# A change to a kernel

A Trainium2 kernel in raw Bass. Each change is traced through the code before it is run; then its result is given, and at the end why.

## The inputs

From the reference program:

~~~python
D_MODEL = 1024
BATCH = 1
SEQ = 512
DEPTH = 1
N_META = 16
SSM_WIDTH = 1024
SSM_GROUP = 16
SSM_GROUPS = SSM_WIDTH // SSM_GROUP
SSM_STATE = 64
DT_MIN = 1e-3
DT_MAX = 1e-1
HGRN_WIDTH = 1024
HGRN_HEAD_DIM = 128
HGRN_HEADS = HGRN_WIDTH // HGRN_HEAD_DIM
HGRN_CHUNK = 16
D_FF = 2816
CONV_WIDTH = 3
EPS = 1e-6
IN_COLS = SSM_WIDTH + 4 * HGRN_WIDTH + 2 * D_MODEL
GRID_W = 64
N_MEM = 256
HEAD_DIM = 64
NA_HEADS = 6
NA_WIDTH = NA_HEADS * HEAD_DIM
NA_WIN_ROWS = 8
NA_WIN_COLS = 16
RW_HEADS = 6
RW_WIDTH = RW_HEADS * HEAD_DIM
DECAY_LORA = 64
AAA_LORA = 64
GATE_LORA = 128
MEM_HEADS = 4
MEM_WIDTH = MEM_HEADS * HEAD_DIM
N_BRANCH = 3
N_EXPERTS = 16
EC_CAPACITY = 2
EXPERT_FF = 2 * D_MODEL
RMS_EPS = 1e-6
GN_EPS = 64e-5
IN_WIDTHS = (NA_WIDTH, NA_WIDTH, NA_WIDTH, RW_WIDTH, RW_WIDTH, RW_WIDTH, DECAY_LORA, AAA_LORA, GATE_LORA, MEM_WIDTH, D_MODEL, D_MODEL, D_MODEL)
D_IN = sum(IN_WIDTHS)
_drawn_inputs = setup_inputs
def setup_inputs(seed=0):
    out = dict(first_inputs(seed))
    for name, value in second_inputs(seed + 1).items():
        if name != "x":
            out[name + "_2"] = value
    return out
def setup_inputs(seed=0):
    import zlib
    import numpy as np
    out = dict(_drawn_inputs(seed))
    spreads = {}
    factors = {'ssm_lambda_re': 64.0,
     'ssm_b_re': 3.042,
     'ssm_b_im': 3.367,
     'ssm_c_re': 3.165,
     'ssm_c_im': 3.294,
     'hgrn_norm_g': 4.797,
     'ffn_norm_g': 2.764,
     'conv_b': 4.631,
     'norm_mix_g_2': 3.333,
     'norm_mem_g_2': 8.0,
     'na_rpb_2': 32.689,
     'rw_mu_w_2': 25.702,
     'rw_w2_2': 2.913,
     'rw_a0_2': 3.421,
     'rw_k_k_2': 55.52,
     'rw_k_a_2': 5.349,
     'rw_ln_g_2': 44.136,
     'rw_ln_b_2': 58.128,
     'norm_ffn_g_2': 11.905,
     'norm_final_g_2': 7.766}
    for name, (base, spread) in spreads.items():
        noise = np.random.default_rng([zlib.crc32(name.encode()), seed]).standard_normal(out[name].shape)
        drawn = base * np.exp(spread * noise) if base else spread * noise
        out[name] = jnp.asarray(drawn.astype(out[name].dtype))
    for name, factor in factors.items():
        out[name] = (out[name] * factor).astype(out[name].dtype)
    return out
~~~

## The kernel

This version passes the check below. Parts that the changes do not touch are left out, as marked.

~~~python
from contextlib import ExitStack
import itertools
import numpy as np
import concourse.bass as bass
from concourse import mybir
P = 128
ALU = mybir.AluOpType
ACT = mybir.ActivationFunctionType
F32 = mybir.dt.float32
X = mybir.AxisListType.X
D_MODEL = 1024
KT = D_MODEL // P
# ... lines 13 to 258 left out
def conv_gated_ffn(nc, stage, x_dram, x_high, x_low, sq_sum, w, w_high, w_low, w_up_dram, conv_w_dram, conv_b_dram, w_down_dram,
                   out_dram):
    K, T = x_dram.shape
    TO = out_dram.shape[1]
    first = T - TO
# ... lines 264 to 269 left out
    with ExitStack() as ctx:
# ... lines 271 to 312 left out
        with nc.Block() as block:
            @block.sync
            def _(sp):
                for n in range(2, items):
# ... lines 317 to 323 left out
                    else:
# ... lines 325 to 327 left out
                        if half == 1:
# ... lines 329 to 332 left out
                            sp.dma_start(res_of(m), x_dram[m * P:(m + 1) * P, first:]).then_inc(res_loaded[m % 2], 16)
            @block.tensor
            def _(pe):
# ... lines 336 to 355 left out
                for n in range(FT, items):
# ... lines 357 to 364 left out
                    for i in range(PIECE_K):
# ... lines 366 to 369 left out
                        done = three_passes(nc, prod[:, m % 2, 0, 0, 0:TO], high[:, columns], low[:, columns],
                                            a_high[:, k, first:], a_low[:, k, first:], k == 0, k == FT - 1)
# ... lines 372 to 496 left out
def in_and_s5_weights(nc, stage, x_dram, gain_dram, w_dram, lam_dram, b_dram, c_dram, d_dram, eye_dram, ident_dram, ident,
# ... lines 498 to 500 left out
    with ExitStack() as ctx:
# ... lines 502 to 568 left out
        with nc.Block() as block:
# ... lines 570 to 655 left out
            def _(act):
# ... lines 657 to 670 left out
                def store(n):
                    act.wait_ge(out_ready, n + 1)
                    to = u_dram[n * P:(n + 1) * P, :] if n < KT else p_dram[(n - KT) * P:(n - KT + 1) * P, :]
                    act.dma_start(to, out[:, n % 2]).then_inc(stored[n % 2], 16)
# ... lines 675 to 692 left out
                def load_toep(j, i):
                    first = 7 - j
                    act.dma_start(toep[16 * j:16 * j + 16, i, :, first:, :].rearrange("h g t m -> h g (t m)"),
                                  taps[32 * i:32 * i + 16, :, :, 0:CHUNK - first, :].rearrange(
# ... lines 697 to 712 left out
                for n in range(IN_TILES):
# ... lines 714 to 724 left out
                    if n >= 1:
                        store(n - 1)
# ... lines 727 to 731 left out
                store(IN_TILES - 1)
# ... lines 733 to 1114 left out
def hgrn2(nc, stage, p_dram, first_f, lb, gain_dram, ident_dram, mask_dram, out_dram, x_high, x_low, x_scale, w_dram, w, w_high, w_low,
# ... lines 1116 to 1126 left out
    with ExitStack() as ctx:
# ... lines 1128 to 1139 left out
        before = sb("before", [P, 2, HCHUNKS])
# ... lines 1141 to 1228 left out
        with nc.Block() as block:
# ... lines 1230 to 1273 left out
            def _(act):
# ... lines 1275 to 1286 left out
                def exponentials(h, first=False):
# ... lines 1288 to 1294 left out
                    if first:
# ... lines 1296 to 1535 left out
            def _(pe):
# ... lines 1537 to 1567 left out
                def output(n):
# ... lines 1569 to 1574 left out
                    first = states_before(n) - 1
# ... lines 1576 to 1579 left out
                    for j in range(count):
# ... lines 1581 to 1583 left out
                        else:
                            pe.wait_ge(state_ready, first + j + 1)
                            state = states[:, (first + j) % RING]
# ... lines 1587 to 1595 left out
                def gate_products(first, last):
                    for at in range(first, last):
# ... lines 1598 to 1627 left out
HEAD_DIM = 64
# ... lines 1629 to 1634 left out
N_MEM = 256
# ... lines 1636 to 1643 left out
def attentions(nc, stage, na_q, na_k, na_v, first_bias, ident, mem_q_dram, mem_kv_dram, bias_dram, y_rw, w_dram, x_high, x_low, w, w_high, w_low):
    T = SEQ
    QT = T // P
    CT = {"na": NA_WIDTH // P, "mem": MEM_WIDTH // P}
    pairs = [("na", c, t) for c in range(CT["na"]) for t in range(QT)] + [("mem", c, t) for c in range(CT["mem"])
# ... lines 1649 to 1651 left out
    v_tiles = [("na", t, j) for t in range(QT) for j in range(2)] + [("mem", 0, j) for j in range(2)]
    with ExitStack() as ctx:
        sb, ps, sem = opener(nc, ctx, stage)
        q = {"na": na_q, "mem": sb("mem_q", [P, CT["mem"], T])}
        k = {"na": na_k, "mem": sb("mem_k", [P, CT["mem"], KEYS])}
        v = {"na": na_v, "mem": sb("mem_v", [P, CT["mem"], KEYS])}
# ... lines 1658 to 1667 left out
        y = {"na": sb("y", [P, CT["na"], T]), "mem": sb("mem_y", [P, CT["mem"], T])}
        bank = ps("bank", [P, 8, 512])
        mem_loaded = sem("mem_loaded")
# ... lines 1671 to 1693 left out
        def grid(a, c, rows, first, columns):
            return a[:, c].rearrange("p (r w) -> p r w", r=GRID_ROWS)[:, rows, first:first + columns]
# ... lines 1696 to 1698 left out
        outs = [("na", c) for c in range(CT["na"])] + [("mem", c) for c in range(CT["mem"])]
        with nc.Block() as block:
            @block.sync
            def _(sp):
                sp.dma_start(v["mem"][:], mem_kv_dram[MEM_WIDTH:].rearrange("(c p) t -> p c t", p=P)).then_inc(mem_v_loaded, 16)
                for c in range(1, CT["na"]):
                    sp.dma_start(bias[c][:], bias_dram[:, 2 * c:2 * c + 2]).then_inc(bias_loaded[c], 16)
                for dst, src in ((q["mem"], mem_q_dram), (k["mem"], mem_kv_dram[0:MEM_WIDTH])):
                    sp.dma_start(dst[:], src.rearrange("(c p) t -> p c t", p=P)).then_inc(mem_loaded, 16)
# ... lines 1708 to 1711 left out
            def _(pe):
# ... lines 1713 to 1726 left out
                def scores(n):
                    kind, c, t = pairs[n]
                    if n == NA_U:
                        pe.wait_ge(mem_loaded, 32)
# ... lines 1731 to 1904 left out
RCHUNK = 32
# ... lines 1906 to 1929 left out
def front(nc, stage, h_dram, gains_dram, w_dram, par_dram, mu_l_dram, lora_dram, ident_dram, x_high, x_low, scale, ident, raw, raw_l, out,
# ... lines 1931 to 1934 left out
    with ExitStack() as ctx:
# ... lines 1936 to 2035 left out
        with nc.Block() as block:
# ... lines 2037 to 2166 left out
            def _(act):
# ... lines 2168 to 2186 left out
                def store(n):
                    m = n - RW_TILES
                    act.wait_ge(out_ready, n + 1)
                    act.dma_start(p_dram[m * P:(m + 1) * P, :], out[:, m % 2]).then_inc(stored[m % 2], 16)
# ... lines 2191 to 2258 left out
                for n in range(tiles):
# ... lines 2260 to 2272 left out
                    if n > RW_TILES:
                        store(n - 1)
# ... lines 2275 to 2280 left out
                store(tiles - 1)
# ... lines 2282 to 2284 left out
            def _(dve):
# ... lines 2286 to 2337 left out
                def x_tiles(first):
                    dve.wait_ge(scale_ready, 2)
                    for k in range(first, first + 4):
# ... lines 2341 to 2426 left out
                    if k_tile == 1:
                        split_w_low(0)
                    split_x_low(k_tile)
                split_w_low(1)
                nc.vector.memset(blocks[:], 0.0).then_inc(consts_ready, 1)
                nc.vector.memset(resets[:], 1.0).then_inc(consts_ready, 1)
                dve.wait_ge(consts_ready, 2)
                nc.vector.memset(blocks[0:64, 0:64], 1.0).then_inc(consts_ready, 1)
                nc.vector.memset(blocks[64:P, 64:P], 1.0).then_inc(consts_ready, 1)
                nc.vector.memset(eps[:], EPS).then_inc(consts_ready, 1)
                nc.vector.memset(resets[:, 0:T:RCHUNK], 0.0).then_inc(consts_ready, 1)
                dve.wait_ge(consts_ready, 6)
                for n in range(tiles):
                    if n == 0:
                        for k_tile in range(KT // 2):
                            add_squares(k_tile)
                    elif n == 1:
                        split_w_low(2)
                        for k_tile in range(KT // 2, KT):
                            add_squares(k_tile)
                    elif n == 2:
                        split_w_low(3)
                        means()
                        split_w_low(4)
                    elif n == 3:
                        for m in range(4):
                            finish(m)
                    else:
                        split_w_low(n + 1)
                    if n == FRONT_X:
                        dve.wait_ge(par_loaded, 48)
                        nc.vector.tensor_scalar(keep_mu[:], par[:, MU_R:W0], -1.0, 1.0, ALU.mult, ALU.add).then_inc(keeps_ready, 1)
                        nc.vector.tensor_scalar(keep_l[:], mu_l[:], -1.0, 1.0, ALU.mult, ALU.add).then_inc(keeps_ready, 1)
                        nc.vector.tensor_scalar(keep_k[:], par[:, K_A], -1.0, 1.0, ALU.mult, ALU.add).then_inc(keeps_ready, 1)
                    if FRONT_X <= n < FRONT_X + 2:
                        x_tiles(4 * (n - FRONT_X))
                    if n - 1 in FRONT_LOWER:
                        mask_lower(FRONT_LOWER.index(n - 1))
                    for d, i in preparing(n):
                        prepare(d, i)
                    if n >= 4:
                        finish(n)
BRANCH_K = (NA_WIDTH // P, MEM_WIDTH // P, RW_WIDTH // P)
SIDE_GATES = 3 * KT - FRONT_GATES
SIDE_FIRST = 12
# ... lines 2472 to 2480 stand in the diff
MEM_SLOTS = {group * len(GROUP_STEPS) + part + len(FIRST_STEPS): n for n, (group, part) in enumerate(
    ((3, 2), (3, 3), (4, 0), (4, 2), (4, 3), (5, 3), (6, 0)))}
MEM_HIGH, MEM_SQUARES, MEM_ADD, MEM_SUM, MEM_SCALE = (0, 1), (2, 3), 4, 5, 6
SWEEPS = (range(1, 10), range(10, 16), range(16, 22), range(22, RCHUNK - 1))
FIELD = HEAD_DIM + RCHUNK
RECORD = 3 * FIELD + 2 * HEAD_DIM
def rwkv7(nc, stage, ar, bh, kh, v, bonus, ends, lat_g, ident, par_dram, g2_dram, masks_dram, eyes_dram, tri_dram, x_high, x_low, scale,
          w_dram, mem_dram, mem_gain_dram, p_dram, kv_dram, mem, mem_high, mem_low, na_loads, w, w_high, w_low, flat, sweep):
    T = SEQ
    TM = N_MEM
    groups = [(d, i) for d in range(2) for i in range(T // P)]
    G = len(groups)
    heads_all = 2 * RW_X
    kv_tiles = range(SIDE_FIRST, SIDE_FIRST + MEM_TILES)
    with ExitStack() as ctx:
        sb, ps, sem = opener(nc, ctx, stage)
        par = sb("par", [P, RW_COLS, RW_X])
        g2 = sb("g2", [P, RW_WIDTH])
        blocks = sb("blocks", [P, P])
        ones = sb("ones", [P, P])
        masks = sb("masks", [P, 2, 3, RCHUNK])
        eye_head = sb("eye_head", [P, HEAD_DIM])
        eps = sb("eps", [P, 2])
        out = sb("out", [P, 2, T])
        mem_sq = sb("mem_sq", [P, KT // 2, TM])
        mem_gain = sb("mem_gain", [P, KT])
        y = sb("y", [P, RW_X, T])
        states = sb("states", [P, 2, heads_all, HEAD_DIM])
        rec = sb("rec", [P, 2, heads_all, RECORD])
        lower = sb("lower", [P, 2, 2, RW_X * (T // P), RCHUNK])
        bank = ps("bank", [P, 8, 512])
        sq = rec[:].rearrange("p g n f -> p (g n f)")[:, 0:RW_X * T].rearrange("p (x t) -> p x t", x=RW_X)
        flat_all = flat[:].rearrange("p r t -> p (r t)")
        mem_sums = flat_all[:, 0:2 * TM].rearrange("p (j t) -> p j t", j=2)
        mem_scale = flat_all[:, 2 * TM:3 * TM]
        TURN_BANK = (2, 5, 2)
        SCORE_BANK = 3
        FIRST_BANK = 5
        LOWER_BANK = (3, 6)
        SOLVE_BANK = 6
        END_BANK = 2
        STEP_BANK = 2
        INTER_BANK = 4
        GATE_BANK = (7, 2, 3)
        B_TOK, K_TOK, V_TOK = (slice(n * FIELD, n * FIELD + HEAD_DIM) for n in range(3))
        BR, KA, KR = (slice(n * FIELD + HEAD_DIM, (n + 1) * FIELD) for n in range(3))
        WW = slice(3 * FIELD, 3 * FIELD + HEAD_DIM)
        ZZ = slice(3 * FIELD + HEAD_DIM, RECORD)
        loaded = sem("loaded")
        masks_loaded = sem("masks_loaded")
# ... lines 2531 to 2537 left out
        mem_loaded = sem("mem_loaded")
# ... lines 2539 to 2584 left out
            return a.rearrange("p x (c t) -> p x c t", t=RCHUNK)
        def by_pair(a):
            return a.rearrange("p x (h n) -> p x h n", h=2)
        def ends_of(banks, first, n):
            return bank[:, banks, first:first + RW_X * n].rearrange("p c (x n) -> p x c n", x=RW_X)
        def place(s, d):
            chunk = s if d == 0 else RSTEPS - 1 - s
            i, c = divmod(chunk, P // RCHUNK)
            first = i * P + (c % 2) * HEAD_DIM
            return chunk, c // 2, slice(first, first + HEAD_DIM)
        def of_rows(d):
            return lower[:, d].rearrange("p e n t -> p (e n) t")
        of_matrix = flat[0:MATRICES].rearrange("p r t -> p (r t)")
        def state_count(s, d):
            return 2 * (s - 1) + d + 1
        def group_slot(g):
            return len(FIRST_STEPS) + len(GROUP_STEPS) * g
        def scan_slot(s, d):
            return group_slot(G) + 2 * (s - 1) + d
        def starting(slot):
            return [n for n in range(SIDE_TILES) if SIDE_UPTO[slot] <= KT * n < SIDE_UPTO[slot + 1]]
        def ended(slot):
            return [n for n in range(SIDE_TILES) if slot >= 0 and SIDE_UPTO[slot] < KT * (n + 1) <= SIDE_UPTO[slot + 1]]
        def w_row(n):
            if n in kv_tiles:
                return FRONT_TILES + n - SIDE_FIRST
            return FRONT_TILES - SIDE_GATES + (n if n < SIDE_FIRST else n - MEM_TILES)
        def stores_to(n):
            if n in kv_tiles:
                return kv_dram[(n - SIDE_FIRST) * P:(n - SIDE_FIRST + 1) * P, :], out[:, n % 2, 0:TM]
            at = w_row(n) - RW_TILES
            return p_dram[at * P:(at + 1) * P, :], out[:, n % 2]
        with nc.Block() as block:
            @block.sync
            def _(sp):
                def load_w(n):
                    if n > 2:
                        sp.wait_ge(w_ready, n - 2)
                    sp.dma_start(w[:, n % 2].rearrange("p k m -> p (k m)"), w_dram[w_row(n) * P:(w_row(n) + 1) * P, :]).then_inc(
                        w_loaded[n % 2], 16)
                def load_inverse(d):
                    sp.dma_start(of_rows(d), tri_by_rows(tri_dram, 2 * d + 1)).then_inc(inverse_loaded, 16)
                sp.dma_start(masks[:], masks_dram).then_inc(masks_loaded, 16)
                load_inverse(0)
                load_w(2)
# ... lines 2630 to 2637 stand in the diff
                    if n == 9:
                        sp.wait_ge(swept, SWEPT)
                        sp.dma_start(tri_by_matrix(tri_dram, 3), of_matrix).then_inc(flat_stored, 16)
                        sp.wait_ge(flat_stored, 16)
                        load_inverse(1)
                    if n == kv_tiles.stop + 1:
                        sp.wait_ge(side_made, kv_tiles.stop)
                        for dst, src in na_loads:
                            sp.dma_start(dst, src).then_inc(na_loaded, 16)
                sp.wait_ge(na_loaded, 16 * len(na_loads))
            @block.scalar
            def _(act):
                def split_w_high(n):
                    if n >= 2:
                        act.wait_ge(w_loaded[n % 2], 16 * (n // 2))
                        act.wait_ge(side_made, n - 1)
                    nc.scalar.copy(w_high[:, n % 2], w[:, n % 2]).then_inc(w_high_ready, 1)
                def store(n):
                    act.wait_ge(out_ready, n + 1)
                    to, made = stores_to(n)
                    act.dma_start(to, made).then_inc(stored[n % 2], 16)
                def side(slot):
                    for n in starting(slot):
                        if n + 1 < SIDE_TILES:
                            split_w_high(n + 1)
                    for n in ended(slot - 2):
                        store(n)
# ... lines 2665 to 2671 stand in the diff
                    if i in MEM_SQUARES:
                        j = MEM_SQUARES.index(i)
                        if j == 1:
                            act.wait_ge(mem_summed, 1)
                        nc.scalar.activation(mem_sq[:], mem[:, 4 * j:4 * j + 4], ACT.Square).then_inc(mem_squared, 1)
                    if i == MEM_SCALE:
                        act.wait_ge(consts_ready, 6)
                        act.wait_ge(mem_sum_made, 1)
                        nc.scalar.activation(mem_scale, bank[:, 0, 0:TM], ACT.Ln, bias=eps[:, 1:2], scale=1.0 / D_MODEL).then_inc(
                            mem_scale_ready, 1)
                        act.wait_ge(mem_scale_ready, 1)
                        nc.scalar.activation(mem_scale, mem_scale, ACT.Exp, scale=-0.5).then_inc(mem_scale_ready, 1)
                def turned_rows(g, x):
                    act.wait_ge(turned, RW_X * g + x + 1)
                    if g >= 2:
                        act.wait_ge(y_made, g - 1)
                    fields = rec[:, g % 2, 2 * x:2 * x + 2, 0:4 * FIELD].rearrange("p e (j f) -> p j e f", f=FIELD)
                    nc.scalar.copy(fields[..., 0:HEAD_DIM], bank[:, TURN_BANK[x]].rearrange(
                        "p (j e n) -> p j e n", j=4, e=2)).then_inc(tok_ready, 1)
                def parts(g):
                    d, at = tile_of(g)
                    act.wait_ge(ends_made, g + 1)
                    for j, to in ((1, kh), (0, bh)):
                        if j == 0:
                            act.wait_ge(ends_read, 4 * g + 2)
                        banks = slice(END_BANK + 2 * j, END_BANK + 2 * j + 2)
                        nc.scalar.copy(by_pair(to[:, d, :, at]), ends_of(banks, RW_X * FIELD, HEAD_DIM)).then_inc(parts_read, 1)
                def first_rows(g):
                    d, at = tile_of(g)
                    if d == 0:
                        act.wait_ge(y_made, g + 1)
                        nc.scalar.copy(by_chunk(y[:, :, at]), ends_of(slice(END_BANK, END_BANK + 4), 0, RCHUNK)).then_inc(y_copied, 1)
                def solved(g):
                    act.wait_ge(z_made, g + 1)
                    for b, first, last in ((0, 0, 4), (1, 4, heads_all)):
                        nc.scalar.copy(rec[:, g % 2, first:last, 3 * FIELD:RECORD],
                                       bank[:, SOLVE_BANK + b, 0:(last - first) * P].rearrange("p (n f) -> p n f", f=P)).then_inc(
                            z_ready, 1)
                nc.scalar.preload_act_table_set("natural_log_exp_and_others")
                for x in range(RW_X):
                    turned_rows(0, x)
                for slot in range(len(FIRST_STEPS)):
                    side(slot)
                for g in range(G):
                    slot = group_slot(g)
                    if g + 1 < G:
                        turned_rows(g + 1, 0)
                        turned_rows(g + 1, 1)
                    solved(g)
                    if g + 1 < G:
                        turned_rows(g + 1, 2)
                    side(slot)
                    side(slot + 1)
                    parts(g)
                    side(slot + 2)
                    first_rows(g)
                    side(slot + 3)
                act.wait_ge(loaded, 32)
                for x in range(RW_X):
# ... lines 2731 to 2740 stand in the diff
                    act.wait_ge(tail, RW_X + x + 1)
                    nc.scalar.activation(sq[:, x], y[:, x], ACT.Square).then_inc(dev_squared, 1)
                for x in range(RW_X):
                    act.wait_ge(var_made, x + 1)
                    nc.scalar.activation(sq[:, x], bank[:, INTER_BANK + x], ACT.Ln, bias=eps[:, 0:1], scale=1.0 / HEAD_DIM).then_inc(
                        var_logs, 1)
# ... lines 2747 to 2752 stand in the diff
            def _(pe):
                def side(slot):
                    for q in range(SIDE_UPTO[slot], SIDE_UPTO[slot + 1]):
                        n, k = divmod(q, KT)
                        s = n % 2
                        if k == 0:
                            if n >= 1:
                                pe.wait_ge(w_ready, n)
                            if n >= 2:
                                pe.wait_ge(out_ready, n - 1)
                            if n == SIDE_FIRST:
                                pe.wait_ge(mem_low_ready, KT)
                                pe.wait_ge(mem_scale_ready, 1)
                        if n in kv_tiles:
                            done = three_passes(nc, bank[:, s, 0:TM], w_high[:, s, k], w_low[:, s, k], mem_high[:, k],
                                                mem_low[:, k], k == 0, k == KT - 1)
                        else:
                            done = three_passes(nc, bank[:, s], w_high[:, s, k], w_low[:, s, k], x_high[:, k], x_low[:, k],
                                                k == 0, k == KT - 1)
                        if k == KT - 1:
                            done.then_inc(side_made, 1)
                    if MEM_SLOTS.get(slot) == MEM_SUM:
                        pe.wait_ge(consts_ready, 6)
                        pe.wait_ge(mem_summed, 3)
                        pe.wait_ge(out_ready, SIDE_FIRST - 1)
                        nc.tensor.matmul(bank[:, 0, 0:TM], ones[:], mem_sums[:, 0], start=True, stop=True).then_inc(mem_sum_made, 1)
                def turn(g, x):
                    d, at = tile_of(g)
                    if x == 0 and g >= 2:
                        pe.wait_ge(y_copied, min(g - 1, G // 2))
                        if g - 1 > G // 2:
                            pe.wait_ge(y_added, g - 1 - G // 2)
                    if x == 1 and g >= 1:
                        pe.wait_ge(z0_ready, g)
                    if x == 2:
                        pe.wait_ge(tok_ready, RW_X * g + 1)
                    for j, a in enumerate((bh[:, d, x, at], kh[:, d, x, at], v[:, d, x, at], ar[:, d, x, 0, at])):
                        last = nc.tensor.transpose(bank[:, TURN_BANK[x], j * P:(j + 1) * P], a, ident[:])
                    last.then_inc(turned, 1)
                def scores(g):
                    d, at = tile_of(g)
                    if g >= 1:
                        pe.wait_ge(masked, 2 * g)
                    for x in range(RW_X):
                        first = 3 * RCHUNK * x
                        for c in range(4):
                            chunk = slice(at.start + c * RCHUNK, at.start + (c + 1) * RCHUNK)
                            for e in range(2):
                                nc.tensor.matmul(bank[rows(c), SCORE_BANK + e, first:first + RCHUNK], bh[heads(e), d, x, chunk],
                                                 ar[heads(e), d, x, 1, chunk], start=True, stop=True)
                        first += RCHUNK
                        for c in range(4):
                            chunk = slice(at.start + c * RCHUNK, at.start + (c + 1) * RCHUNK)
                            for e in range(2):
                                last = nc.tensor.matmul(bank[rows(c), SCORE_BANK + e, first:first + 2 * RCHUNK],
# ... lines 2808 to 2873 left out
                    turn(0, x)
                scores(0)
                side(0)
                starts(0)
                side(1)
                for g in range(G):
                    slot = group_slot(g)
                    if g + 1 < G:
                        turn(g + 1, 0)
                        turn(g + 1, 1)
                    solve(g)
                    if g + 1 < G:
                        turn(g + 1, 2)
                        scores(g + 1)
                    side(slot)
                    if g + 1 < G:
                        starts(g + 1)
                    side(slot + 1)
                    finish_ends(g)
                    side(slot + 2)
                    finish_rows(g)
                    side(slot + 3)
                pe.wait_ge(consts_ready, 6)
                pe.wait_ge(loaded, 32)
                pe.wait_ge(y_added, G // 2)
                nc.tensor.matmul(bank[:, GATE_BANK[0]], g2[:, 0:P], lat_g[:], start=True, stop=True).then_inc(gate_made, 1)
                for s in range(1, RSTEPS):
                    for d in range(2):
                        chunk, j, at = place(s, d)
                        pe.wait_ge(state_ready, state_count(s, d))
                        if s < RSTEPS - 1:
                            for x in range(RW_X):
                                for e in range(2):
                                    last = nc.tensor.matmul(bank[heads(e), STEP_BANK + d, HEAD_DIM * x:HEAD_DIM * (x + 1)],
                                                            ar[heads(e), d, x, j, at], states[heads(e), s % 2, RW_X * d + x],
                                                            start=True, stop=True)
                            last.then_inc(step_made, 1)
                        tokens = rows(chunk)
                        for x in range(RW_X):
                            for e in range(2):
                                last = nc.tensor.matmul(bank[heads(e), INTER_BANK + x, tokens], states[heads(e), s % 2, RW_X * d + x],
                                                        v[heads(e), d, x, tokens], start=(s == 1 and d == 0),
                                                        stop=(s == RSTEPS - 1 and d == 1))
                        last.then_inc(inter_made, 1)
                        side(scan_slot(s, d))
# ... lines 2919 to 2933 stand in the diff
                    dve.wait_ge(w_high_ready, n)
                    if n >= 2:
                        dve.wait_ge(side_made, n - 1)
                    nc.vector.tensor_tensor(w_low[:, n % 2], w[:, n % 2], w_high[:, n % 2].bitcast(F32),
                                            ALU.subtract).then_inc(w_ready, 1)
                def finish_side(n):
                    s = n % 2
                    dve.wait_ge(side_made, n + 1)
                    if n >= 2:
                        dve.wait_ge(stored[s], 16 * (n // 2))
                    if n in kv_tiles:
                        dve.wait_ge(mem_scale_ready, 2)
                        nc.vector.tensor_tensor(out[:, s, 0:TM], bank[:, s, 0:TM], mem_scale, ALU.mult).then_inc(out_ready, 1)
                    else:
                        nc.vector.tensor_tensor(out[:, s], bank[:, s], scale[:], ALU.mult).then_inc(out_ready, 1)
                def side(slot):
                    for n in starting(slot):
                        if n + 1 < SIDE_TILES:
                            split_w_low(n + 1)
                    for n in ended(slot - 1):
                        finish_side(n)
                    memory(MEM_SLOTS.get(slot))
                def memory(i):
                    if i in MEM_HIGH:
                        for k in range(4 * i, 4 * i + 4):
                            dve.wait_ge(mem_high_ready, k + 1)
                            nc.vector.scalar_tensor_tensor(mem_low[:, k], mem[:, k], mem_gain[:, k:k + 1],
                                                           mem_high[:, k].bitcast(F32),
                                                           ALU.mult, ALU.subtract).then_inc(mem_low_ready, 1)
                    if i in MEM_SQUARES:
                        j = MEM_SQUARES.index(i)
                        dve.wait_ge(flat_stored, 16)
                        dve.wait_ge(mem_squared, j + 1)
                        nc.vector.tensor_reduce(mem_sums[:, j], mem_sq[:].rearrange("p k t -> p t k"), X, ALU.add).then_inc(
                            mem_summed, 1)
                    if i == MEM_ADD:
                        dve.wait_ge(mem_summed, 2)
                        nc.vector.tensor_tensor(mem_sums[:, 0], mem_sums[:, 0], mem_sums[:, 1], ALU.add).then_inc(mem_summed, 1)
                def mask(g):
                    d = groups[g][0]
                    dve.wait_ge(scores_made, g + 1)
                    if g >= 2:
                        dve.wait_ge(y_made, g - 1)
                    for e in range(2):
                        made = bank[:, SCORE_BANK + e, 0:RW_X * 3 * RCHUNK].rearrange("p (x q t) -> p x q t", x=RW_X, q=3)
# ... lines 2979 to 3026 left out
                dve.wait_ge(consts_ready, 4)
                nc.vector.memset(blocks[0:64, 0:64], 1.0).then_inc(consts_ready, 1)
                nc.vector.memset(blocks[64:P, 64:P], 1.0).then_inc(consts_ready, 1)
                dve.wait_ge(masks_loaded, 16)
                mask(0)
                side(0)
                first_z(0)
                side(1)
                dve.wait_ge(eye_loaded, 16)
                for g in range(G):
                    slot = group_slot(g)
                    if g < len(SWEEPS):
                        invert(g)
                    if g + 1 < G:
                        mask(g + 1)
                    side(slot)
                    if g + 1 < G:
                        first_z(g + 1)
                    side(slot + 1)
                    read_ends(g)
                    side(slot + 2)
                    add_rows(g)
                    side(slot + 3)
                def over(a):
                    return a.unsqueeze(2).broadcast_to([P, RW_X, HEAD_DIM])
                def rest(s, d):
                    _, j, at = place(s, d)
                    return (bh, kh)[j][:, d, :, at]
                of = [slice(RW_X * d, RW_X * d + RW_X) for d in range(2)]
                dve.wait_ge(parts_read, 2 * G)
                for d in range(2):
                    nc.vector.tensor_tensor(states[:, 1, of[d]], rest(0, d), over(ends[:, 0, of[d]]), ALU.mult).then_inc(
                        state_ready, 1)
                for s in range(1, RSTEPS):
                    for d in range(2):
                        if s < RSTEPS - 1:
                            dve.wait_ge(step_made, state_count(s, d))
                            if s >= 2:
                                dve.wait_ge(inter_made, state_count(s - 1, d))
                            to = states[:, (s + 1) % 2, of[d]]
                            nc.vector.tensor_tensor(to, rest(s, d), bank[:, STEP_BANK + d, 0:RW_X * HEAD_DIM].rearrange(
                                "p (n k) -> p n k", k=HEAD_DIM), ALU.add).then_inc(step_added, 1)
                            dve.wait_ge(step_added, state_count(s, d))
                            nc.vector.tensor_tensor(to, to, over(ends[:, s, of[d]]), ALU.mult).then_inc(state_ready, 1)
                        side(scan_slot(s, d))
# ... lines 3072 to 3089 stand in the diff
                    nc.vector.scalar_tensor_tensor(y[:, x], y[:, x], par[:, LN_G, x:x + 1], bonus[:, x], ALU.mult,
                                                   ALU.add).then_inc(tail, 1)
                    dve.wait_ge(tail, count + 2 * x + 2)
                    dve.wait_ge(gate_made, x + 1)
                    nc.vector.tensor_tensor(bonus[:, x], y[:, x], bank[:, GATE_BANK[x]], ALU.mult).then_inc(out_made, 1)
ROUTER_GROUPS = 4
def merge_and_router(nc, stage, x_high, x_low, w, w_high, w_low, gate_dram, x_dram, w_dram, gain_dram, router_dram, constants,
                     acc, xg, router_parts, square_sums, first_down, first_down_dram):
    T = SEQ
    TT = T // P
    branch_of = [b for b, kt in enumerate(BRANCH_K) for _ in range(kt)]
    first_k = [sum(BRANCH_K[:b]) for b in range(3)]
    tiles = 2 * KT
    with ExitStack() as ctx:
        sb, ps, sem = opener(nc, ctx, stage)
        m_high = sb("m_high", [P, KT, T], F32R)
        m_low = sb("m_low", [P, KT, T], F32R)
        gates = sb("gates", [P, 2, 3, T])
        gated = sb("gated", [P, 3, T])
        merged = sb("merged", [P, 2, T])
        sq = sb("sq", [P, 2, T])
        sq_sum = sb("sq_sum", [P, T])
        gain = sb("gain", [P, KT])
        router = sb("router", [P, KT, P // ROUTER_GROUPS])
        one = sb("one", [P, 1])
        bank = ps("bank", [P, 8, 512])
        w_loaded = [sem(f"w_loaded{s}") for s in range(2)]
        gates_loaded = [sem(f"gates_loaded{s}") for s in range(2)]
        acc_loaded = [sem(f"acc_loaded{m}") for m in range(KT)]
        small_loaded = sem("small_loaded")
        w_high_ready = sem("w_high_ready")
        w_ready = sem("w_ready")
        y_ready = sem("y_ready")
        gates_ready = sem("gates_ready")
        gated_ready = sem("gated_ready")
        added = sem("added")
        m_high_ready = sem("m_high_ready")
        m_ready = sem("m_ready")
        acc_ready = sem("acc_ready")
        squared = sem("squared")
        sq_added = sem("sq_added")
        xg_ready = sem("xg_ready")
        one_ready = sem("one_ready")
        routed = sem("routed")
        sums_made = sem("sums_made")
# ... lines 3135 to 3288 left out
def expert_ffn(nc, stage, acc, xg, router_parts, square_sums, select, ident, slots, gain, late_parts, first_down, gate_dram, up_dram,
# ... lines 3290 to 3301 left out
    with ExitStack() as ctx:
# ... lines 3303 to 3383 left out
        def store(eng, u):
            half, q = u // FT, u % FT
            cols = slice(half * TH, (half + 1) * TH)
            eng.dma_start(out_pairs[:, :, q, cols], acc_pairs[:, :, q, cols]).then_inc(stored, 16)
        with nc.Block() as block:
            @block.sync
            def _(sp):
# ... lines 3391 to 3398 left out
                for u in range(2 * FT):
                    if u < FT or u % 2 == 0:
                        sp.wait_ge(scaled, 2 * u + 2)
                        store(sp, u)
                sp.wait_ge(stored, 16 * 2 * FT)
            @block.tensor
            def _(pe):
# ... lines 3406 to 3474 left out
                def output(n, first=0, upto=FT):
                    e, c, s = n // FC, n % FC, n % 2
                    weights = first_down[:] if n == 0 else ring[:, slot_of(n, 2)]
                    if first == 0:
# ... lines 3479 to 3483 left out
                    for j in range(first, upto):
# ... lines 3485 to 3576 left out
            def _(act):
# ... lines 3578 to 3652 left out
                for u in range(FT + 1, 2 * FT, 2):
                    act.wait_ge(scaled, 2 * u + 2)
                    store(act, u)
# ... lines 3656 to 3774 left out
def two_blocks(nc, d, out_dram):
# ... lines 3776 to 3856 left out
    with late, ExitStack() as keep:
# ... lines 3858 to 3866 left out
        mem = nc.alloc_sbuf_tensor_at("rw_mem", [P, KT, N_MEM], F32, offset=place)
# ... lines 3868 to 3871 left out
        with ExitStack() as recurrent:
# ... lines 3873 to 3899 left out
            rwkv7(nc, "rw", ar, bh, kh, v, bonus, ends, lat_g, ident, d["rw_par"], d["rw_g2_2"], d["rw_masks"], d["rw_eyes"], tri,
                  x_high, x_low, scale, d["w_in_2"], d["mem"], d["norm_mem_g_2"], p2, kv, mem, mem_high, mem_low, na_loads,
# ... lines 3902 to 3908 left out
        def kept_late(name, shape):
            return late.enter_context(nc.sbuf_tensor(name, shape, F32, side="right"))
# ... lines 3911 to 3918 left out
        late_parts = [kept_late("scatter", [P, 2, SEQ]), kept_late("hot_aff", [P, 2, SEQ // P, 2, CAPACITY]),
                      kept_late("ye", [P, 2, 512]),
                      late.enter_context(nc.sbuf_tensor("hot_odd", [P, SEQ // P, 4 * CAPACITY], mybir.dt.float32r, side="right"))]
# ... lines 3922 to 3935 left out
def laid_out(v):
    d = {}
    d["h"] = np.concatenate([v["meta_tokens"], v["x"][0]], axis=0).T
    d["mem"] = v["mem_2"][0].T
# ... lines 3940 to 4009 left out
~~~

## The check

Each version is built for the chip and then run in the instruction-level simulator with its race detector on. The run must end, and the outputs must be finite and agree with the reference within bounds. A version can fail by a data race, a semaphore race, a deadlock, NaN or inf, wrong values, a read of memory that it has not written, or a refusal by the build. The simulator fills memory that was never written with NaN and refuses most reads of bytes that still belong to an earlier tile.

## Change 1, to the kernel above

~~~diff
--- before.py
+++ after.py
@@ -2472,9 +2472,9 @@
 SIDE_TILES = SIDE_GATES + MEM_TILES
 RW_GROUPS = 2 * (SEQ // P)
 FIRST_STEPS = (4, 4)
-GROUP_STEPS = (5, 2, 5, 2)
+GROUP_STEPS = (5, 2, 4, 2)
 SCAN_STEPS = (1, 0, 1, 0, 1)
-TAIL_STEPS = (2, 2, 2)
+TAIL_STEPS = (2, 2, 2, 8)
 SIDE_STEPS = FIRST_STEPS + GROUP_STEPS * RW_GROUPS + SCAN_STEPS * (2 * (RSTEPS - 1) // len(SCAN_STEPS)) + TAIL_STEPS
 SIDE_UPTO = (0, *itertools.accumulate(SIDE_STEPS))
 assert SIDE_UPTO[-1] == SIDE_TILES * KT
@@ -2630,8 +2630,11 @@
                 sp.dma_start(eye_head[:], eyes_dram).then_inc(eye_loaded, 16)
                 for n in range(3, SIDE_TILES):
                     load_w(n)
-                    if n == 6:
-                        sp.dma_start(mem[:], mem_dram.rearrange("(k p) t -> p k t", p=P)).then_inc(mem_loaded, 16)
+                    if 5 <= n < 9:
+                        first = 2 * (n - 5)
+                        sp.dma_start(mem[:, first:first + 2], mem_dram.rearrange("(k p) t -> p k t", p=P)[:, first:first + 2]).then_inc(
+                            mem_loaded, 16)
+                    if n == 8:
                         sp.dma_start(mem_gain[:], mem_gain_dram).then_inc(mem_loaded, 16)
                         for dst, src in ((par, par_dram), (g2, g2_dram)):
                             sp.dma_start(dst[:], src).then_inc(loaded, 16)
@@ -2665,7 +2668,7 @@
                     memory(MEM_SLOTS.get(slot))
                 def memory(i):
                     if i in MEM_HIGH:
-                        act.wait_ge(mem_loaded, 32)
+                        act.wait_ge(mem_loaded, 80)
                         for k in range(4 * i, 4 * i + 4):
                             nc.scalar.activation(mem_high[:, k], mem[:, k], ACT.Copy,
                                                  scale=mem_gain[:, k:k + 1]).then_inc(mem_high_ready, 1)
@@ -2731,10 +2734,10 @@
                     nc.scalar.activation(bonus[:, x], bonus[:, x], ACT.Identity, bias=par[:, LN_B, x:x + 1]).then_inc(
                         bonus_ready, 1)
                 slot = scan_slot(1, 0)
-                while slot < len(SIDE_STEPS):
+                while slot < len(SIDE_STEPS) - 1:
                     side(slot)
                     slot += 1
-                for last in range(len(SIDE_STEPS) - 2, len(SIDE_STEPS)):
+                for last in range(len(SIDE_STEPS) - 3, len(SIDE_STEPS) - 1):
                     for n in ended(last):
                         store(n)
                 for x in range(RW_X):
@@ -2747,6 +2750,7 @@
                 for x in range(RW_X):
                     act.wait_ge(var_logs, x + 1)
                     nc.scalar.activation(sq[:, x], sq[:, x], ACT.Exp, scale=-0.5).then_inc(var_rooted, 1)
+                store(SIDE_TILES - 1)
                 for s in range(2):
                     act.wait_ge(stored[s], 16 * ((SIDE_TILES + 1 - s) // 2))
             @block.tensor
@@ -2919,15 +2923,16 @@
                 for x in range(1, RW_X):
                     nc.tensor.matmul(bank[:, GATE_BANK[x]], g2[:, x * P:(x + 1) * P], lat_g[:], start=True, stop=True).then_inc(
                         gate_made, 1)
-                side(len(SIDE_STEPS) - 3)
+                side(len(SIDE_STEPS) - 4)
                 for x in range(RW_X):
                     pe.wait_ge(tail, x + 1)
                     nc.tensor.matmul(bank[:, INTER_BANK + x], blocks[:], y[:, x], start=True, stop=True).then_inc(mean_made, 1)
+                side(len(SIDE_STEPS) - 3)
                 side(len(SIDE_STEPS) - 2)
-                side(len(SIDE_STEPS) - 1)
                 for x in range(RW_X):
                     pe.wait_ge(dev_squared, x + 1)
                     nc.tensor.matmul(bank[:, INTER_BANK + x], blocks[:], sq[:, x], start=True, stop=True).then_inc(var_made, 1)
+                side(len(SIDE_STEPS) - 1)
             @block.vector
             def _(dve):
                 def split_w_low(n):
@@ -3072,18 +3077,20 @@
                 dve.wait_ge(inter_made, 2 * (RSTEPS - 1))
                 for x in range(RW_X):
                     nc.vector.tensor_tensor(y[:, x], y[:, x], bank[:, INTER_BANK + x], ALU.add).then_inc(tail, 1)
-                side(len(SIDE_STEPS) - 3)
+                side(len(SIDE_STEPS) - 4)
                 for x in range(RW_X):
                     dve.wait_ge(mean_made, x + 1)
                     nc.vector.scalar_tensor_tensor(y[:, x], bank[:, INTER_BANK + x], -1.0 / HEAD_DIM, y[:, x], ALU.mult,
                                                    ALU.add).then_inc(tail, 1)
+                side(len(SIDE_STEPS) - 3)
                 side(len(SIDE_STEPS) - 2)
-                side(len(SIDE_STEPS) - 1)
-                for n in ended(len(SIDE_STEPS) - 1):
+                for n in ended(len(SIDE_STEPS) - 2):
                     finish_side(n)
                 dve.wait_ge(bonus_ready, RW_X)
                 count = 2 * RW_X
                 for x in range(RW_X):
+                    if x == 2:
+                        finish_side(SIDE_TILES - 1)
                     dve.wait_ge(var_rooted, x + 1)
                     nc.vector.tensor_tensor(y[:, x], y[:, x], sq[:, x], ALU.mult).then_inc(tail, 1)
                     dve.wait_ge(tail, count + 2 * x + 1)
~~~

### Trace

1. The diff, hunk by hunk.
   - Constants: `GROUP_STEPS` (5,2,5,2) becomes (5,2,4,2) and `TAIL_STEPS` gains an 8. This moves `SIDE_UPTO`, so it moves which matmul step each engine's `side(slot)` reaches.
   - Sync: `mem` arrives in four DMAs at n = 5..8 on `mem_loaded`. `mem_gain`, `par` and `g2` move to n = 8.
   - Scalar `memory`: the wait on `mem_loaded` goes from 32 to 80.
   - Scalar tail: the slot loop ends one slot earlier, the `ended` range shifts by one, and `store(SIDE_TILES - 1)` comes after the Exp loop.
   - Tensor tail: `side` calls are renumbered, with the last after the variance matmuls (banks 0/1 against `INTER_BANK + x`).
   - Vector tail: `side` calls are renumbered, and `finish_side(SIDE_TILES - 1)` sits at x == 2.

2. Total steps. There are 2 * (512 // 128) = 8 groups. The group sum drops from 14 to 13, so 8 steps are removed, and the tail adds 8. With 512/32 = 16 scan steps, the total is 8 + 104 + 18 + 14 = 144 = 18 tiles * 8. `assert SIDE_UPTO[-1] == SIDE_TILES * KT` holds as before.

3. `mem` loads. Do the increments reach 80? n = 5, 6, 7, 8 give first = 0, 2, 4, 6, each covering two k-slices on both sides, so all 8 are written: 4 * 16, plus 16 for `mem_gain`, is 80. The Scalar wait asks for the full total. The Trainium skill page on DMA says intermediate values of a shared semaphore do not tell which transfer landed; only the full 80 is awaited, so this closes. Can n = 8 be reached before that wait? `load_w(8)` needs `w_ready` 6, which is tile 5's low split. That split is issued when tile 4 starts (q = 32), at slot 9 (`SIDE_UPTO[9]` = 32, where group 1 starts at slot 6 with 21, then 26, 28, 32). `MEM_HIGH` first runs in slot 16. Closed.

4. Tail, last tile. `SIDE_UPTO` has 2 + 32 + 30 + 4 = 68 slots, and slot 67 covers q = 136..143, all of tile 17.
   - Tensor at k == 0 needs `w_ready` 17 and `out_ready` 16. Split 17 is issued when tile 16 starts, and tile 15 finishes in an earlier slot.
   - Vector calls `side` up to slot 66, which finishes `ended(65)`, and then finishes `ended(66)` by hand. Tile 17 is finished once, at x == 2.
   - Scalar's `side(66)` stores `ended(64)`, then slots 65 and 66, then tile 17 after all Exps.
   - Tensor's variance matmuls do not wait on tile 17, and Vector's x == 2 waits only on `side_made` 18. No cycle is found here.
   - Tile 17 uses bank 1, while the variance results are in banks 4 to 6. Closed.

5. Slots bound to absolute positions. `MEM_SLOTS` is keyed by slot index, not by q: (3,2)→16, (3,3)→17, (4,0)→18, (4,2)→20, (4,3)→21, (5,3)→25, (6,0)→26. The number of entries in `GROUP_STEPS` is still 4, so these slots are unmoved while the tiles under them have moved. Does each slot's wait still find its tile done?

6. `MEM_SUM`, slot 25, on Tensor. After the slot's matmuls it executes `pe.wait_ge(out_ready, SIDE_FIRST - 1)`, which is `out_ready` ≥ 11, meaning tiles 0..10 are finished by Vector.
   - Before the change: `SIDE_UPTO[22]` = 8 + 5 * 14 = 78, then 83, 85, 90, 92. Tile 10 is q = 80..87, so it ends in slot 24. Vector finishes it in its slot 25 through `ended(slot - 1)`, and the wait is met.
   - After the change: `SIDE_UPTO[22]` = 8 + 5 * 13 = 73, then 78, 80, 84, 86. Slot 25 covers q = 84 and 85. Tile 10 still lacks q = 86 and 87, and `if k == KT - 1: done.then_inc(side_made, 1)` for it fires in slot 26 (q = 86..90).

7. Can another path supply the eleventh `out_ready`? The printed increments are in `finish_side`, one per tile, and Scalar's `store(n)` waits for n + 1, which agrees with that count. `finish_side(10)` waits `side_made` ≥ 11. Tensor has issued only ten tile ends by then (tile 9 ends at q = 79, in slot 23). Tensor's queue executes its waits in program order, so q = 86 and 87 stand behind the `out_ready` wait. Vector calls `finish_side(10)` in slot 27 and can only block there. The cycle is: Tensor waits for `out_ready` 11, which needs `side_made` 11, which needs Tensor's slot 26.

8. Is the Tensor wait reached? Its neighbours are `consts_ready` 6 and `mem_summed` 3. `mem_summed` 3 comes from slots 18, 20 and 21, whose inputs are `mem` (step 3) and `flat_stored`. The `flat_stored` DMA is issued at n == 9, after `load_w(9)` needs `w_ready` 7. That is tile 6's split, issued when tile 5 starts at q = 40, in slot 12, ahead of slot 18. Even if one of these earlier waits stalled, the result would be the same kind of stop.

9. Is an earlier race possible? Before slot 25 the altered pieces are the `mem` DMAs, which write disjoint slices and are awaited in full, the loads of `mem_gain`, `par` and `g2`, which move to n = 8, and shifted tile steps still guarded by `w_ready`, `out_ready` and `stored`. `mem` is allocated at `offset=place`, where `place` is set in left-out lines, and no printed line shows another user of those bytes during this stage.

10. Weighing. The tail restructuring and the split load both close. The one fault is the `MEM_SUM` wait in group 5's last slot: it demands tile 10 complete two matmul steps before Tensor issues them. It depends on fixed program order alone, so it occurs on every schedule. The forecast is a hang in `rwkv7` at slot 25.

Verdict before the run: it deadlocks (chance of passing: 3 in 100).

### Result

The version deadlocked.

~~~text
DeadlockException: Deadlock detected!
simulate(): machine quiescent with 9 timeline(s) still parked — deadlock:
  Core 0: DVE waits for PE, PE waits for DVE.
  Core 0: DVE is stuck at I-19197 (EventSemaphore, just before kernel.py:2985): rw_scores_made (Sem123) is 7 and must be >= 8. PE I-18002 (Matmult, kernel.py:2811) would add 1, but comes 86 instructions after I-17910, where PE is stuck.
  Core 0: PE is stuck at I-17910 (Matmult, kernel.py:2782): rw_out_ready (Sem108) is 10 and must be >= 11. DVE I-19207 (TensorTensor, kernel.py:2953) would add 1, but comes 7 instructions after I-19197, where DVE is stuck; 7 more instructions would add to it.
  Core 0: SP is stuck at I-15811 (DMACopy, kernel.py:2623): rw_w_ready (Sem106) is 11 and must be >= 12. DVE I-19202 (TensorTensor, kernel.py:2942) would add 1, but comes 4 instructions after I-19197, where DVE is stuck; 5 more instructions would add to it.
  Core 0: ACT is stuck at I-15999 (EventSemaphore, just before kernel.py:2692): rw_turned (Sem121) is 21 and must be >= 22. PE I-17916 (Matmult, kernel.py:2794) would add 1, but comes 5 instructions after I-17910, where PE is stuck; 2 more instructions would add to it.
  Core 0: PL is stuck at I-19454 (EventSemaphore, just before kernel.py:27): barrier_Pool_Activation_PE_DVE_SP_gather (Sem96) is 0 and must be >= 4. ACT I-19445 (Drain, just before kernel.py:1849) would add 1, but comes 51 instructions after I-15999, where ACT is stuck; 15 more instructions would add to it.
~~~

## Trying a fix

Steps 6 and 7 found it: PE at 2782 has rw_out_ready 10 of 11. DVE stops at mask(7), before finish_side(10). The sum needs slot 27, where DVE finishes tile 10; slot 26 is too early if first_z(7) needs starts(7). The scale moves to 28.

~~~diff
--- before.py
+++ after.py
@@ -2480,5 +2480,5 @@
 assert SIDE_UPTO[-1] == SIDE_TILES * KT
 MEM_SLOTS = {group * len(GROUP_STEPS) + part + len(FIRST_STEPS): n for n, (group, part) in enumerate(
-    ((3, 2), (3, 3), (4, 0), (4, 2), (4, 3), (5, 3), (6, 0)))}
+    ((3, 2), (3, 3), (4, 0), (4, 2), (4, 3), (6, 1), (6, 2)))}
 MEM_HIGH, MEM_SQUARES, MEM_ADD, MEM_SUM, MEM_SCALE = (0, 1), (2, 3), 4, 5, 6
 SWEEPS = (range(1, 10), range(10, 16), range(16, 22), range(22, RCHUNK - 1))
~~~

Tile 10 ends in slot 26 and Vector finishes it in slot 27, so Tensor can sum in bank 0 there. Slot 28 issues q = 93 to 95 before tile 12 waits at q = 96, so Scalar's split of tile 13 gets side_made 12 and then makes the scale. The new risk is parts(6) before Scalar's slot 28: its inputs likely come from finish_ends(6) and read_ends(6), both left out. The tail counts agree. Chance of passing: 88 in 100.

The patched version passed the check.

The run confirms that the deadlock is gone; it was not run on a chip. The patch cures it: the `out_ready` wait stays, and no part of the change is given up. That slot 26 is too early rests on the left-out `first_z` and `starts` and was not run, and `parts(6)` was likewise read through left-out lines. No other slot in `MEM_SLOTS` is shown to need mending. No run tested the split load or the tail alone.

## Why change 1 failed

The rule is in the printed loops: each engine passes its waits in program order, so a Tensor wait on `out_ready` placed by slot may ask only for a tile that Tensor has ended and that Vector can finish without anything behind that wait. `MEM_SLOTS` is keyed by slot, while tiles follow `SIDE_UPTO`. Before the change tile 10 ended one slot ahead of the sum, and that spacing alone protected the wait. A chip would hang too: the Trainium skill's page on debugging hangs names an unsatisfiable set of semaphore waits as a cause (not run).

The trace in hindsight. The forecast of a hang was right; steps 5 to 7 decided it.
Step 3: "which is tile 5's low split" is false, as is its slot 9. `w_ready` counts tiles 1..17 in this stage, so 6 is tile 6's split, issued as tile 5 starts (q = 40) in slot 11.
Step 8: "tile 6's split, issued when tile 5 starts at q = 40, in slot 12" is false. It is tile 7's, as tile 6 starts (q = 48) in slot 14, still before 18.
Step 7: "can only block there" is false. Vector parked earlier, in `mask(7)` before slot 26.
Step 4: "Vector's x == 2 waits only on `side_made` 18" is false. `finish_side(17)` also waits for `stored[1]` ≥ 128, the stores of the eight odd tiles 1..15, which Scalar issues before its Ln and Exp loops, so no cycle arises.
Step 9 rested on left-out lines. The patched version keeps the split load and the tail and passed, which bears out the closings of steps 3 and 4 in the simulator, though for the two together.

To carry over. When per-slot step counts change, recompute `SIDE_UPTO` at every slot keyed by position, and check that each Tensor wait there for finished tiles asks only for tiles whose last step Tensor has already issued and whose finish on Vector does not stand behind a wait that Tensor feeds only later.
